# A change to a kernel

A Trainium2 kernel in raw Bass. Each change is traced through the code before it is run; then its result is given, and at the end why.

## The inputs

From the reference program:

~~~python
D_MODEL = 2048
BATCH = 1
SEQ = 256
DEPTH = 1
HEAD_DIM = 128
N_GDN_HEADS = 8
N_MOBA_HEADS = 8
GDN_WIDTH = N_GDN_HEADS * HEAD_DIM
MOBA_WIDTH = N_MOBA_HEADS * HEAD_DIM
MIX_WIDTH = GDN_WIDTH + MOBA_WIDTH
IN_PROJ_WIDTH = 4 * GDN_WIDTH + 2 * N_GDN_HEADS + 3 * MOBA_WIDTH
GDN_CONV = 4
GDN_CHUNK = 64
MOBA_BLOCK = 256
MOBA_TOPK = 3
MOBA_Q_CHUNK = 64
REL_BUCKETS = 32
REL_MAX_DIST = 128
MEM_LEN = 256
N_XATTN_HEADS = 4
XATTN_WIDTH = N_XATTN_HEADS * HEAD_DIM
D_FF = 5632
FFN_CONV = 3
EPS = 1e-6
NEG = -1e30
DEPTH_2 = 2
N_A_LAYERS = max(DEPTH_2 // 2, 1)
N_B_LAYERS = DEPTH_2 - N_A_LAYERS
SSM_EXPAND = 2
D_INNER = SSM_EXPAND * D_MODEL
SSM_HEAD_DIM = 64
SSM_HEADS = D_INNER // SSM_HEAD_DIM
SSM_GROUPS = 8
D_STATE = 128
D_CONV = 4
CHUNK = 128
GN = SSM_GROUPS * D_STATE
CONV_DIM = D_INNER + 2 * GN
D_IN_PROJ = D_INNER + CONV_DIM + SSM_HEADS
ATT_HEAD_DIM = 64
ATT_HEADS = D_MODEL // ATT_HEAD_DIM
KV_HEADS = 4
Q_PER_KV = ATT_HEADS // KV_HEADS
WINDOW = 128
def setup_inputs(seed=0):
    out = dict(first_inputs(seed))
    for name, value in second_inputs(seed + 1).items():
        if name != "x":
            out[name + "_2"] = value
    return out
def setup_inputs(seed=0):
    import zlib
    import numpy as np
    out = dict(_drawn_inputs(seed))
    spreads = {}
    factors = {'gdn_norm_g': 7.437,
     'moba_norm_g': 4.18,
     'xattn_norm_g': 8.0,
     'mem_norm_g': 8.0,
     'ffn_norm_g': 4.477,
     'ffn_conv_b': 6.281,
     'a_conv_b_2': 6.036,
     'a_d_2': 2.733,
     'a_norm_w_2': 64.003,
     'kv_b_2': 8.0,
     'b_q_bias_2': 194.851,
     'b_sinks_2': 36.624}
    for name, (base, spread) in spreads.items():
        noise = np.random.default_rng([zlib.crc32(name.encode()), seed]).standard_normal(out[name].shape)
        drawn = base * np.exp(spread * noise) if base else spread * noise
        out[name] = __import__('jax').numpy.asarray(drawn.astype(out[name].dtype))
    for name, factor in factors.items():
        out[name] = (out[name] * factor).astype(out[name].dtype)
    return out
~~~

## The kernel

This version passes the check below. Parts that the changes do not touch are left out, as marked.

~~~python
import math
from collections import deque
from contextlib import ExitStack
import concourse.bass as bass
from concourse import mybir
import numpy as np
F32 = mybir.dt.float32
F32R = mybir.dt.float32r
I32 = mybir.dt.int32
ACT = mybir.ActivationFunctionType
ALU = mybir.AluOpType
AX = mybir.AxisListType
P = 128
S = 256
# ... lines 15 to 76 left out
    def up(self, *event, also=None, frees=None):
        self.n += 1
        self.at[event] = self.n
        if also is not None:
            self.at[also] = self.n
        if frees is not None:
            self.freed[frees] = (self.name, self.n)
        return self.handle, 1
# ... lines 85 to 88 left out
    def of(self, *event):
        return self.handle, self.counts[self.name][event] if self.counts else 1
class Line:
    def __init__(self, engine):
        self.engine, self.seen = engine, {}
    def wait_ge(self, handle, count):
        if self.seen.get(handle.num, 0) < count:
            self.seen[handle.num] = count
            self.engine.wait_ge(handle, count)
GDN = [None, None, "sq", ["sums", "eg"], None, ["rows", "tv"], None, ["kk", "tt"], None, "l0", None, "a1", "b1", "a2", "b2", "a3", "b3", "a4", "b4",
       "a5", "b5", "a6", "b6", "v0", "st", "xx", "v1", "o", "ns", None, "nr", "lo"]
ATT = ["tb", ["lg", "v"], "sm", "sn", None, "bk", "pv", "ns", "nr", "lo"]
XAT = ["lg", "sn", None, "tr", "o"]
SSM = ["u0", ["cb", "x0", "x1", "ds"], None, ["st", "l0"], "u1", ["yo", "ec", "y0"], None, None, "l1", None, "y1", "sq", None,
       None, "ns", None, "nr", "lo"]
SWA = [None, "rope", None, "lg", "sm", "sn", None, None, None, "bk", None, "pv", "lo"]
GAPS = (1, 2, 1, 2, 2)
BANKS = {
    ("gdn", "sums"): ("S", "D"), ("gdn", "eg"): ("E",), ("gdn", "rows"): ("Q", "K", "B"), ("gdn", "tv"): ("V",), ("gdn", "tt"): ("T",),
    ("gdn", "kk"): ("A", "C"), ("gdn", "l0"): ("0",), ("gdn", "v0"): ("v0",), ("gdn", "st"): ("st",),
    ("gdn", "xx"): ("xx",), ("gdn", "v1"): ("v1",), ("gdn", "o"): ("o",), ("gdn", "ns"): ("ns",),
    ("gdn", "nr"): ("nr",),
    ("att", "v"): ("v",), ("att", "lg"): ("l0", "l1"), ("att", "bk"): ("k0", "k1"), ("att", "pv"): ("o",),
    ("att", "ns"): ("ns",), ("att", "nr"): ("nr",),
    ("xat", "lg"): ("l",), ("xat", "tr"): ("t",), ("xat", "o"): ("o",),
    ("ssm", "cb"): ("c",), ("ssm", "x0"): ("x0",), ("ssm", "x1"): ("x1",), ("ssm", "ds"): ("d",),
    ("ssm", "st"): ("s",), ("ssm", "ec"): ("e",), ("ssm", "yo"): ("y",), ("ssm", "l0"): ("l00", "l01"), ("ssm", "y0"): ("y0",),
    ("ssm", "l1"): ("l10", "l11"), ("ssm", "y1"): ("y1",), ("ssm", "ns"): ("ns",), ("ssm", "nr"): ("nr",),
    ("swa", "lg"): ("l0", "l1"), ("swa", "bk"): ("k0", "k1"), ("swa", "pv"): ("o",),
    ("norm", "sums"): ("s",), ("norm", "rows"): ("r",), ("toep", "t"): ("t",), ("ba", "b"): ("t",),
    ("mem", "tok"): ("t",), ("mem", "rows"): ("r",), ("kvt", "t"): ("t",), ("time", "t"): ("t",),
    ("vd", "t"): ("t",), ("ln", "stat"): ("m", "k"), ("ln", "sub"): ("c",), ("ln", "rows"): ("r",), ("ln", "more"): ("r",),
    ("mid", "s"): ("s",),
}
for l in range(1, 7):
    BANKS["gdn", f"a{l}"] = ("a",) if l == 1 else ("a", "t")
    BANKS["gdn", f"b{l}"] = ("b",)
class Plan:
    def __init__(self):
        self.steps, self.products, self.chunks = [], {}, []
        self.bank, self.before = {}, {}
        self.ring = deque(range(3, 8))
        self.held = {i: None for i in range(8)}
        self.evacs, self.small, self.turn = deque(), deque(), 0
        self.issued = self.split = self.used = 0
        self.late = True
        self.convs = self.gates = self.big = 0
        self.bigs = []
# ... lines 137 to 142 stand in the diff
            self.ring.append(i)
        self.bank[label], self.before[label] = i, self.held[i]
        self.held[i] = label
    def step(self, kind, *what):
        for b in BANKS.get((kind, what[1] if kind == "ln" else what[-1] if what else None), ()):
            self.give_bank((kind, *what, b))
        self.steps.append((kind, *what))
    def slot(self):
        self.turn += 1
        for _ in range(len(self.small)):
            task, names, gap, due = self.small.popleft()
            if self.turn < due:
                self.small.append((task, names, gap, due))
                continue
            for name in names[0] if isinstance(names[0], list) else [names[0]]:
                if name is not None:
                    self.step(*task, *(name if isinstance(name, tuple) else (name,)))
            if names[1:]:
                self.small.append((task, names[1:], gap, self.turn + gap))
        for _ in range(len(self.evacs)):
            key, names = self.evacs.popleft()
            if names[0] is not None:
                self.step(names[0], key)
            if names[1:]:
                self.evacs.append((key, names[1:]))
    def begin(self, task, names, gap=1, first=1):
        self.small.append((task, names, gap, self.turn + first))
# ... lines 170 to 174 left out
    def pump(self, upto):
        while self.split < upto:
            while self.issued < self.split + RAW - 1:
                self.step("issue", self.issued)
                self.issued += 1
            self.step("split", self.split)
            self.split += 1
            while self.issued < self.split + RAW - 1:
                self.step("issue", self.issued)
                self.issued += 1
    def use(self, chunk):
        i = self.used
        self.used += 1
        self.chunks.append(chunk)
        self.pump(i + AHEAD + (not self.late))
        return i
    def more(self, i):
        if self.late:
            self.pump(i + 1 + AHEAD)
    def product(self, key, name, m, src, kt, evac, parts=None, **more):
        parts = parts or [(k, min(k + CK, kt)) for k in range(0, kt, CK)]
        p = self.products[key] = dict(name=name, m=m, src=src, kt=kt, evac=evac, at=0, **more)
        self.number(key, p)
        for k0, k1 in parts:
            i = self.use((name, m, k0, k1, 1))
            if k1 - k0 > 4:
                self.step("half", key, i, k0, k0 + 4, k0, False)
                self.slot()
                self.more(i)
                self.step("half", key, i, k0 + 4, k1, k0, True)
            else:
                self.step("half", key, i, k0, k1, k0, True)
# ... lines 207 to 220 left out
    def evac(self, key, p):
# ... lines 222 to 224 left out
        self.step("evac", key)
        self.low_parts()
        if p["evac"] == "up":
            self.lows.append(("lowup", key[1]))
        v = VERSION.get(key[:-1])
        if v is not None:
            self.lows.append(("xlow", v, key[-1]))
        layer = LAYER.get(key[:-1])
        if layer is not None and 0 < key[-1] < 15:
            self.lows.append(("lnsq", layer, key[-1]))
        if p["evac"] in ("conv", "gate"):
            self.evacs.append((key, [None, "convA", "gateA", "cB"] if p["evac"] == "conv" else [None, "gateA", "cB"]))
        if p["evac"] == "kv" and key[1] > 3:
            self.begin(("kvt", key[1]), ["t"], 1, 2)
        if p["evac"] == "bkv":
            if key[1] < 2:
                self.begin(("kd", key[1]), [None, "rope"])
            else:
                self.begin(("vd", key[1]), [None, None, None, None, "t"])
    def low_parts(self):
        for what in self.lows:
            self.step(*what)
        self.lows = []
    def ln(self, layer):
        self.step("ln", layer, "stat")
        self.step("ln", layer, "sub", 4)
        self.step("ln", layer, "rows")
        self.step("ln", layer, "more")
        self.step("ln", layer, "sub", 6)
        if layer:
            self.step("ln", layer, "sub", 14)
    def three(self, keys, name, src, evac):
        for m, key in enumerate(keys):
            self.products[key] = dict(name=name, m=m, src=src, kt=16, evac=evac, at=0)
            self.number(key, self.products[key])
        first = self.used
        for k0 in (0, CK):
            self.chunks += [(name, m, k0, k0 + CK, 1) for m in range(3)]
# ... lines 263 to 271 stand in the diff
                self.step("half", key, i, k1, k1 + 4, k1 // CK * CK, k1 % CK > 0)
                if k1 % CK:
                    self.pump(i + 5)
                if k1 < 8:
                    self.step("ln", 0, "pair", 2 + k1 // 4 * 3 + n)
                if k1 == 12:
                    self.evac(key, self.products[key])
                self.slot()
    def pair(self, name, m, src, kt):
        i = self.use((name, m, 0, kt, 2))
        bank, prior = self.big % 3, self.bigs[-3]
        for j in range(2):
            key = ("xo", m + j)
            self.products[key] = dict(name=name, m=m + j, src=src, kt=kt, evac="pair", at=j * kt, bank=bank, prior=prior, col=j * S)
            self.step("half", key, i, 0, kt, 0, j == 1)
        self.bigs.append(key)
        self.big += 1
        self.step("two", m)
        self.low_parts()
        self.lows += [("xlow", 2, m), ("xlow", 2, m + 1)]
        self.slot()
    def project(self, key, name, places, kt, parts=None, part=0):
        for m in range(16):
            self.product((key, part, m), name, part * 16 + m, places, kt, "res", parts=parts)
        self.low_parts()
    def norm(self, v, gap=1, first=2):
        self.begin(("norm", v), ["sums", "rows"], gap, first)
# ... lines 299 to 301 left out
SMALL = {
    "gdn": ("sums", "eg", "rows", "tv", "kk", "tt", "l0", "v0", "st", "xx", "v1", "o", "ns", "nr"), "att": ("lg", "v", "bk", "pv", "ns", "nr"),
    "xat": ("lg", "tr", "o"), "ssm": ("cb", "x0", "x1", "ds", "st", "ec", "l0", "l1", "yo", "y0", "y1", "ns", "nr"),
    "swa": ("lg", "bk", "pv"), "norm": ("sums", "rows"), "mem": ("tok", "rows"), "time": ("t",), "mid": ("s",), "toep": ("t",),
    "ba": ("p", "b"), "kvt": ("t",), "vd": ("t",),
}
def small(step):
    kind, name = step[0], step[-1]
# ... lines 310 to 312 left out
def opened(steps):
    places, here, run, last = set(), None, 0, None
    for step in [*steps, ("dt",)]:
        if small(step):
# ... lines 317 to 319 left out
            here, run, last = None, 0, step
        elif step[0] == "half":
            key, k0, k1 = step[1], step[3], step[4]
# ... lines 323 to 328 left out
def make_plan():
    q = Plan()
    q.step("start")
    q.issued = 4
    for k in range(16):
        if k in (4, 10):
            q.step("split", k // 6)
        q.step("xsplit", k)
    for i in range(8):
        if i in (2, 6):
            q.step("split", 2 + i // 6)
        q.step("xsquare", i)
    q.split = 4
    q.held_back = []
    q.begin(("norm", 0), ["sums", "rows"], 2, 7)
    for pr in range(4):
        for nm, base in (("q", 0), ("k", 8), ("v", 16)):
            for j in range(2):
                q.product(("g" + nm, pr, j), "w_in", base + 2 * pr + j, 0, 16, "conv", K=4, cw="gdn_cw", ci=base + 2 * pr + j)
                if pr == 0 and nm == "k" and j == 0:
# ... lines 349 to 352 left out
                    q.give_bank(("ba", "p"))
                    q.step("ba", q.use(("w_ba", 0, 0, 2, 1)), "p")
                    q.begin(("ba",), ["b", "t", "e", "r", "l", "g"])
                if pr == 0 and nm == "v" and j == 1:
                    q.begin(("toep",), ["t", None, None, "copies"])
# ... lines 358 to 377 left out
    for what in ("B", 14), ("B", 15), ("L", 14), ("L", 15):
        q.step("mem", *what)
# ... lines 380 to 408 left out
    for kk in range(0, 16, 8):
        i = q.use(("w_dt", 0, kk, kk + 8, 1))
        for k in (kk, kk + 4):
            q.step("dt", i, k, kk)
# ... lines 413 to 444 left out
    for j in range(8):
        q.step("ln", 1, "pair", j)
    q.step("finish")
    n = len(q.chunks)
    q.steps = [s for s in q.steps if s[0] not in ("issue", "split") or s[1] < n + (s[0] == "split")]
# ... lines 450 to 471 left out
def program(nc, d, out, plan, counts, released):
# ... lines 473 to 512 left out
    def T1(i):
        return t1s[:, i, :]
# ... lines 515 to 526 left out
    def bank(*label):
        return banks[plan.bank[label]]
# ... lines 529 to 535 left out
    pe_prod, pe_chunk, pe_norm, pe_ba, pe_toep = (signal("pe_" + n) for n in ("prod", "chunk", "norm", "ba", "toep"))
    pe_gdn, pe_att, pe_mem, pe_xat, pe_dt, pe_ssm, pe_kv, pe_swa, pe_ln = (
        signal("pe_" + n) for n in ("gdn", "att", "mem", "xat", "dt", "ssm", "kv", "swa", "ln"))
    act_w, act_x, act_sq, act_cv, act_os, act_ba, act_toep = (
        signal("act_" + n) for n in ("w", "x", "sq", "cv", "os", "ba", "toep"))
    act_gdn, act_att, act_mem, act_xat, act_dt, act_ssm, act_rot, act_kv, act_swa, act_ln, act_res = (
        signal("act_" + n) for n in ("gdn", "att", "mem", "xat", "dt", "ssm", "rot", "kv", "swa", "ln", "res"))
    dve_w, dve_x, dve_ev, dve_cv, dve_os, dve_ba, dve_norm = (
        signal("dve_" + n) for n in ("w", "x", "ev", "cv", "os", "ba", "norm"))
    dve_gdn, dve_att, dve_mem, dve_xat, dve_dt, dve_ssm, dve_rot, dve_kv, dve_swa, dve_ln = (
# ... lines 546 to 549 left out
    def emptied(label):
        before = plan.before[label]
# ... lines 552 to 555 left out
    def x_last(v):
        return plan.last_of[v]
    conv_keys = [k for k, p in plan.products.items() if p["evac"] == "conv"]
    gate_keys = [k for k, p in plan.products.items() if p["evac"] in ("conv", "gate")]
    def chunk_n(i):
        name, m, k0, k1, nm = plan.chunks[i]
# ... lines 562 to 566 left out
    def places_of(key):
        return plan.products[key]["src"]
# ... lines 569 to 595 left out
    def moving(key, k):
        src = plan.products[key]["src"]
# ... lines 598 to 624 left out
    def tensor(pe):
# ... lines 626 to 643 left out
        def in_two(to, weights, x, first):
            mm(to[:, 0:P], weights, x[:, 0:P], start=first, stop=False)
            mm(to[:, P:S], weights, x[:, P:S], start=False, stop=False)
        def half_of(key, i, k0, k1, c0, last):
            p = plan.products[key]
# ... lines 649 to 655 left out
            for k in range(k0, k1):
# ... lines 657 to 664 left out
                if (key, k) in plan.opened:
# ... lines 666 to 674 left out
        def ba(*what):
            if what[-1] == "p":
                i = what[0]
                to = free(("ba", "p"))[0:16, 0:S]
# ... lines 679 to 687 left out
                m.then_inc(*pe_prod.up("ba", also=("chunk", i)))
            elif what[-1] == "b":
                to = free(("ba", "b", "t"))
# ... lines 691 to 693 left out
        def toep(name):
# ... lines 695 to 698 left out
            to = free(("toep", "t", "t"))
# ... lines 700 to 1020 left out
        def mid(layer, *name):
            if name[0] == "s":
                to = free(("mid", layer, "s", "s"))
                w.wait_ge(*pool_acc.of("mid", layer, 15))
                mm(to[:, 0:S], ones, ACC[:, :], start=True, stop=True).then_inc(
                    *pe_ln.up("mid", layer))
        def ln(layer, name, m=None):
            if name == "stat":
                last, squares, square = XT[:, 15, :], T1(6), T1(3)
                to = free(("ln", layer, name, "m"))
                w.wait_ge(*pool_acc.of("ln", layer, 14))
                mm(to[:, 0:S], ones, ACC[:, :], start=True, stop=False)
                w.wait_ge(*dve_ev.of(("bo", 1, 15) if layer else ("so", 3, 15)))
                mm(to[:, 0:S], ones, last, start=False, stop=True).then_inc(*pe_ln.up("mean", layer))
                to = free(("ln", layer, name, "k"))
                for c in range(2):
                    mm(to[:, c:c + 1], ACC[:, quarter(c)], ones[:, 0:1], start=True, stop=False)
                    mm(to[:, c:c + 1], last[:, quarter(c)], ones[:, 0:1], start=False, stop=True)
                w.wait_ge(*dve_ln.of("sqs", layer, 14))
                w.wait_ge(*act_ln.of("sq", layer, 15))
                for c in range(2):
                    mm(to[:, 2 + c:3 + c], squares[:, quarter(c)], ones[:, 0:1], start=True, stop=False)
                    m = mm(to[:, 2 + c:3 + c], square[:, quarter(c)], ones[:, 0:1], start=False, stop=True)
                m.then_inc(*pe_ln.up("cols", layer))
            elif name == "sub":
                to = free(("ln", layer, name, m, "c"))
                w.wait_ge(*dve_ln.of("mu", layer))
                for j in range(2):
                    mm(to[:, half(j)], ident, XT[:, m + j, :], start=True, stop=False)
                    last = mm(to[:, half(j)], ident, T1(7), start=False, stop=True)
                last.then_inc(*pe_ln.up("sub", layer, m))
            elif name in ("rows", "more"):
                to = free(("ln", layer, name, "r"))
                w.wait_ge(*pool_ln.of("r", layer))
                rows(to, SM(21), 2).then_inc(*pe_ln.up(name, layer))
        def vd(m, name):
            to = free(("vd", m, "t", "t"))
            w.wait_ge(*dve_ev.of(("bkv", m)))
            transposed(to, [T1(m)[:, 0:P], T1(m)[:, P:S]]).then_inc(*pe_kv.up("b", m))
        def swa(ti, name):
            kv = ti // 4
            q2 = T1(6 + ti % 2)
            lg, pt = (T2(1 + 4 * (ti % 4)), T2(2 + 4 * (ti % 4))), (T2(3 + 4 * (ti % 4)), T2(4 + 4 * (ti % 4)))
            if name == "lg":
                w.wait_ge(*pool_swa.of("q2", ti))
                w.wait_ge(*ld_kd[kv].of(1))
                for h in range(2):
                    hs = slice(64 * h, 64 * h + 64)
                    to = free(("swa", ti, "lg", f"l{h}"))
                    mm(to[:, 0:P], q2[hs, 0:P], KM[hs, kv, 0:P], start=True, stop=True)
                    mm(to[:, P:3 * P], q2[hs, P:S], KM[hs, kv, :], start=True, stop=True).then_inc(
                        *pe_swa.up("lg", ti, h))
            elif name == "bk":
                for h in range(2):
                    to = free(("swa", ti, "bk", f"k{h}"))
                    w.wait_ge(*(act_swa if h else dve_swa).of("sn", ti, h))
                    transposed(to, [lg[h][:, quarter(i)] for i in range(3)]).then_inc(*pe_swa.up("bk", ti, h))
            elif name == "pv":
                to = free(("swa", ti, "pv", "o"))
                w.wait_ge(*act_swa.of("pt", ti, 1))
                w.wait_ge(*act_kv.of("b", 3))
                for h in range(2):
                    o = to[64 * h:64 * h + 64, 0:S]
                    vc = slice(64 * (kv % 2), 64 * (kv % 2) + 64)
                    mm(o, VM[:, kv // 2, 0, vc], pt[h][:, 0:S], start=True, stop=False)
                    m = mm(o[:, P:S], VM[:, kv // 2, 1, vc], pt[h][:, S:3 * P], start=False, stop=True)
                m.then_inc(*pe_swa.up("o", ti))
        does = {"half": half_of, "ba": ba, "toep": toep, "norm": norm, "gdn": gdn, "att": att, "mem": mem,
                "kvt": kvt, "xat": xat, "dt": dt, "time": time, "ssm": ssm, "mid": mid, "ln": ln, "vd": vd, "swa": swa}
        for kind, *what in plan.steps:
            if kind in does:
                does[kind](*what)
    @block.scalar
# ... lines 1094 to 1101 stand in the diff
                w.wait_ge(*pe_prod.of("chunk", i - HL))
            act.activation(WH[:, s, 0:n], WR[:, r, 0:n], ACT.Copy).then_inc(*act_w.up(i))
        def x_high(v, k):
            if v:
                w.wait_ge(*pe_prod.of(x_last(v - 1)))
            act.activation(XH[:, k, :], XT[:, k, :], ACT.Copy, scale=pc(SPLIT_G[v], k)).then_inc(*act_x.up(v, k))
        def square_place(v, k):
            return T1(9 if k == 15 else 4 + k % 2)
        def x_square(v, k):
            if 2 <= k < 15:
                w.wait_ge(*pool_acc.of(v, k - 2))
            if k == 15:
                w.wait_ge(*(pe_norm.of("sums", 1) if v > 1 else pe_ba.of("b")))
            act.activation(square_place(v, k), XT[:, k, :], ACT.Square).then_inc(*act_sq.up(v, k))
        def xsplit(k):
            w.wait_ge(*ld_par.of("par"))
            w.wait_ge(*ld_x[k // 4].of(0))
            x_high(0, k)
        def xsquare(i):
            act.activation(h2(T2(8 + i)), XT[:, 2 * i:2 * i + 2, :], ACT.Square).then_inc(*act_sq.up(0, i))
        def store(stage, i, source):
            reader = os_reader(stage, i)
            if reader:
                w.wait_ge(*pe_prod.of(reader))
            act.activation(OS(os_place(stage, i))[0], source, ACT.Copy).then_inc(*act_os.up(stage, i))
        def ba(*what):
            name = what[-1]
            beta, sb_, sc = SM(0), SM(11), SM(12)
            if name == "t":
                to = bank("ba", "b", "t")[:, 0:2 * P].rearrange("p (c x) -> p x c", c=2)
# ... lines 1132 to 1143 left out
        def toep(name):
# ... lines 1145 to 1147 left out
            act.activation(T2(17)[0:8, 0:384], bank("toep", "t", "t")[0:8, 0:384], ACT.Copy).then_inc(
                *act_toep.up("t", frees=("toep", "t", "t")))
        def conv_a(key):
            p = plan.products[key]
# ... lines 1152 to 1158 left out
            if key[0][0] == "g":
                act.activation(y, b[:, at], ACT.Copy, scale=tap).then_inc(*act_cv.up("y", key))
# ... lines 1161 to 1169 left out
        def gate_a(key):
            p = plan.products[key]
# ... lines 1172 to 1178 left out
        def gdn(pr, name):
# ... lines 1180 to 1195 left out
            elif name[0] == "a":
# ... lines 1197 to 1200 left out
                act.activation(blocks(pm, l, 0), packed(from_bank(name, "a")[:, 0:S], l), ACT.Copy).then_inc(
                    *act_gdn.up("pm", pr, l, frees=("gdn", pr, name, "a")))
                if l > 1:
                    w.wait_ge(*pe_gdn.of("t", pr, l - 1))
                    act.activation(blocks(T2(TT), l - 1, 1), blocks(from_bank(name, "t")[:, :], l - 1, 1),
                                   ACT.Copy).then_inc(*act_gdn.up("TT", pr, l - 1, frees=("gdn", pr, name, "t")))
            elif name in ("v0", "st", "v1"):
# ... lines 1208 to 1211 left out
                act.activation(place, from_bank(name, name)[:, 0:S], ACT.Copy).then_inc(
# ... lines 1213 to 1220 left out
        def att(pr, name):
            q, k, v, vt, *lg = (T2(i) for i in SETS[pr % 2])
            if name == "v":
# ... lines 1224 to 1229 left out
                act.activation(vt, bank("att", pr, "v", "v")[:, :], ACT.Copy).then_inc(
# ... lines 1231 to 1239 left out
            elif name == "sn":
                m = SM(14 + 2 * (pr % 2) + 1)
                w.wait_ge(*dve_att.of("inv", pr, 1))
                act.activation(lg[1][:, 0:P], lg[1][:, 0:P], ACT.Copy, scale=m[:, 8:9])
                act.activation(lg[1][:, P:3 * P], lg[1][:, P:3 * P], ACT.Copy, scale=m[:, 9:10]).then_inc(
                    *act_att.up("sn", pr, 1))
            elif name == "bk":
                w.wait_ge(*pe_att.of("lg", pr, 1))
                for j, pt in enumerate((q, k)):
                    w.wait_ge(*pe_att.of("bk", pr, j))
                    act.activation(pt[:, 0:384], bank("att", pr, "bk", f"k{j}")[:, 0:384], ACT.Copy).then_inc(
# ... lines 1251 to 1258 left out
        def mem(*what):
# ... lines 1260 to 1267 left out
            if name == "B":
# ... lines 1269 to 1272 left out
                act.activation(OS(MPLACE[k])[0], mem_tile(k), ACT.Copy, scale=pc("mem_g", k)).then_inc(
                    *act_os.up("mem", k))
        def kvt(m, name):
            w.wait_ge(*pe_kv.of("x", m))
            act.activation(VM[:, m - 4, :, :].rearrange("p a b -> p (a b)"), bank("kvt", m, "t", "t")[:, 0:S],
                           ACT.Copy).then_inc(*act_kv.up("x", m, frees=("kvt", m, "t", "t")))
        def xat(h, name):
# ... lines 1280 to 1286 left out
            elif name == "tr":
                w.wait_ge(*pe_xat.of("tr", h))
                act.activation(T2(4 + h), bank("xat", h, "tr", "t")[:, :], ACT.Copy).then_inc(
# ... lines 1290 to 1311 left out
        def evac(key):
# ... lines 1313 to 1321 left out
            if key[0] == "wg":
# ... lines 1323 to 1326 left out
                act.activation(T1(8), banks[plan.products[key]["bank"]][:, 0:S], ACT.Tanh, scale=0.5).then_inc(
# ... lines 1328 to 1339 left out
        def ssm(g, name):
# ... lines 1341 to 1347 left out
            elif name == "st":
                w.wait_ge(*pe_ssm.of("st", g))
                act.activation(T2(XSC), bank("ssm", g, "st", "s")[:, :], ACT.Copy).then_inc(
# ... lines 1351 to 1359 left out
            elif name == "yo":
                if g:
                    w.wait_ge(*dve_os.of("ssm", 4 * g - 1))
                for i in range(4):
                    y = T2(YY[i // 2])[:, half(i % 2)]
                    w.wait_ge(*pool_ssm.of("d", g, i))
                    act.activation(y, (xs0, xs1)[i // 2][:, half(i % 2)], ACT.Copy, scale=SM(14 + i)[:, 0:1]).then_inc(
# ... lines 1367 to 1371 left out
                    w.wait_ge(*pe_ssm.of("ns", g - 1))
                for c in range(2):
                    w.wait_ge(*pe_ssm.of("l", g, name[1], c))
                    act.activation(T2(GU[c]), bank("ssm", g, name, f"{name}{c}")[:, :], ACT.Exp).then_inc(
                        *act_ssm.up("gu", g, name[1], c, frees=("ssm", g, name, f"{name}{c}")))
            elif name == "sq":
                w.wait_ge(*pe_ssm.of("y", g, 1))
                for hq in range(2):
                    w.wait_ge(*dve_ssm.of("y3", g, hq))
                    act.activation(T2(GU[hq]), T2(YY[hq]), ACT.Square).then_inc(*act_ssm.up("sq", g, hq))
            elif name == "nr":
                for i in range(4):
                    w.wait_ge(*dve_ssm.of("y4", g, i))
                    store("ssm", 4 * g + i, T2(YY[i // 2])[:, half(i % 2)])
        def rot(name):
            if name[0] == "s":
                which = int(name[1])
                w.wait_ge(*dve_rot.of("c", which))
                act.activation(turned[:, half(which)], turned[:, half(which)], ACT.Sin).then_inc(*act_rot.up(which))
        def ln_square(layer, key):
            m = key[-1]
            w.wait_ge(*dve_ev.of(key))
            if m == 0:
                w.wait_ge(*dve_os.of(*(("swa", 15) if layer else ("ssm", 31))))
            if m > 3:
                w.wait_ge(*dve_ln.of("sqs", layer, max(m - 4, 1)))
            act.activation(T1(m % 4), XT[:, m, :], ACT.Square).then_inc(*act_ln.up("sq", layer, m))
        def ln(layer, name, j=None):
            if name == "more":
                w.wait_ge(*pe_ln.of("more", layer))
                w.wait_ge(*(pool_swa.of("q2", 15) if layer else act_rot.of(1)))
                act.activation(T1(9), bank("ln", layer, "more", "r")[:, 0:S], ACT.Copy).then_inc(
                    *act_ln.up("more", layer, frees=("ln", layer, "more", "r")))
            if name != "pair":
                return
            for m in (2 * j, 2 * j + 1):
                bias = pc("ln_b", 16 * layer + m)
                w.wait_ge(*dve_ln.of("b", layer, m))
                if layer or m % 2:
                    act.activation(XT[:, m, :], XT[:, m, :], ACT.Identity, bias=bias).then_inc(*act_ln.up("x", layer, m))
                if layer == 0:
                    w.wait_ge(*pe_prod.of(x_last(3)))
                    if m % 2:
                        w.wait_ge(*act_ln.of("x", 0, m))
                        act.activation(XH[:, m, :], XT[:, m, :], ACT.Copy).then_inc(*act_x.up(4, m))
                    else:
                        act.activation(XH[:, m, :], XT[:, m, :], ACT.Identity, bias=bias).then_inc(*act_x.up(4, m))
        def mid(layer, *name):
            if name[0] == "x":
                m = name[1]
                w.wait_ge(*(pool_x if m % 2 else dve_x).of(4, m))
                if m % 2:
                    act.activation(XT[:, m, :], XT[:, m, :], ACT.Copy, scale=ALPHA).then_inc(*act_res.up("x4", m))
                else:
                    w.wait_ge(*pool_ln.of("b2"))
                    act.activation(XT[:, m, :], XT[:, m, :], ACT.Identity, scale=ALPHA, bias=SM(22)[:, m:m + 1]).then_inc(
                        *act_res.up("x4", m))
        def vd(m, name):
            w.wait_ge(*pe_kv.of("b", m))
            w.wait_ge(*pe_ssm.of("l", 7, "1", 1))
            act.activation(VM[:, m - 2, :, :].rearrange("p a b -> p (a b)"), bank("vd", m, "t", "t")[:, 0:S],
                           ACT.Copy).then_inc(*act_kv.up("b", m, frees=("vd", m, "t", "t")))
        def swa(ti, name):
            lg, pt = (T2(1 + 4 * (ti % 4)), T2(2 + 4 * (ti % 4))), (T2(3 + 4 * (ti % 4)), T2(4 + 4 * (ti % 4)))
            if name == "sm":
                for h in range(2):
                    m = SM(2 * (ti % 4) + h)
                    w.wait_ge(*dve_swa.of("neg", ti, h))
                    act.activation(lg[h][:, 0:P], lg[h][:, 0:P], ACT.Exp, bias=m[:, 2:3], accum_out=m[:, 4:5]).then_inc(
                        *act_swa.up("e0", ti, h))
                    act.activation(lg[h][:, P:3 * P], lg[h][:, P:3 * P], ACT.Exp, bias=m[:, 3:4],
                                   accum_out=m[:, 5:6]).then_inc(*act_swa.up("e1", ti, h))
                    act.activation(m[:, 6:8], m[:, 2:4], ACT.Exp, bias=pc("sinks", 2 * ti + h)).then_inc(
                        *act_swa.up("e2", ti, h))
            elif name == "sn":
                m = SM(2 * (ti % 4) + 1)
                w.wait_ge(*dve_swa.of("inv", ti, 1))
                act.activation(lg[1][:, 0:P], lg[1][:, 0:P], ACT.Copy, scale=m[:, 8:9])
                act.activation(lg[1][:, P:3 * P], lg[1][:, P:3 * P], ACT.Copy, scale=m[:, 9:10]).then_inc(
                    *act_swa.up("sn", ti, 1))
            elif name == "bk":
                if ti > 3:
                    w.wait_ge(*pe_swa.of("o", ti - 4))
                for h in range(2):
                    w.wait_ge(*pe_swa.of("bk", ti, h))
                    act.activation(pt[h][:, 0:384], bank("swa", ti, "bk", f"k{h}")[:, 0:384], ACT.Copy).then_inc(
                        *act_swa.up("pt", ti, h, frees=("swa", ti, "bk", f"k{h}")))
# ... lines 1459 to 1465 stand in the diff
            if kind in does:
                does[kind](*what)
    @block.vector
    def vector(dve):
        w = Line(dve)
        def split(i):
            if i:
                low(i - 1)
        def low(i):
            n, r, s = chunk_n(i), i % RAW, i % HL
            w.wait_ge(*act_w.of(i))
            dve.tensor_tensor(WL[:, s, 0:n], WR[:, r, 0:n], WH[:, s, 0:n].bitcast(F32), ALU.subtract).then_inc(
                *dve_w.up(i))
        def x_low(v, k):
            w.wait_ge(*act_x.of(v, k))
            dve.scalar_tensor_tensor(XL[:, k, :], XT[:, k, :], pc(SPLIT_G[v], k), XH[:, k, :].bitcast(F32),
                                     ALU.mult, ALU.subtract).then_inc(*dve_x.up(v, k))
        def xsplit(k):
            w.wait_ge(*ld_par.of("par"))
            x_low(0, k)
        def store(stage, i, source):
            w.wait_ge(*act_os.of(stage, i))
            h, l = OS(os_place(stage, i))
            dve.tensor_tensor(l, source, h.bitcast(F32), ALU.subtract).then_inc(*dve_os.up(stage, i))
# ... lines 1490 to 1504 left out
        def ba(*what):
# ... lines 1506 to 1509 left out
            if name == "b":
                w.wait_ge(*dve_norm.of("rb", 0))
                w.wait_ge(*pe_prod.of("ba"))
                b1 = T1(9)
                dve.tensor_tensor(b1[0:16, :], bank("ba", "p")[0:16, 0:S], RB[0:16, :], ALU.mult).then_inc(
                    *dve_ba.up("b1", frees=("ba", "p")))
            elif name == "t":
                to = bank("ba", "b", "t")[:, 0:2 * P].rearrange("p (c x) -> p x c", c=2)
                w.wait_ge(*act_ba.of("beta"))
                dve.tensor_scalar(beta, beta, 0.5, 0.5, ALU.mult, ALU.add).then_inc(*dve_ba.up("beta"))
                dve.tensor_tensor(hc(sa), to[:, 8:16, :], bc(pc("dt_b", 0, 8), 2), ALU.add).then_inc(
                    *dve_ba.up("dt", frees=("ba", "b", "t")))
# ... lines 1522 to 1529 left out
        def xsquare(i):
# ... lines 1531 to 1550 left out
        def conv_a(key):
            p = plan.products[key]
# ... lines 1553 to 1561 left out
        def conv_b(key):
            n = plan.products[key]["n"]
# ... lines 1564 to 1587 left out
        def centred(name, part, m):
            layer = 0 if name == "so" else 1
            w.wait_ge(*dve_ln.of("mid", layer))
            w.wait_ge(*pool_acc.of("mid", layer, 15))
            dve.tensor_tensor(XT[:, m, :], XT[:, m, :], RB[:, :] if layer else T1(7), ALU.subtract).then_inc(
                *dve_ln.up("mid", layer, m))
        def evac(key):
            p = plan.products[key]
# ... lines 1596 to 1620 left out
            elif kind == "res":
# ... lines 1622 to 1633 left out
                elif name == "so":
                    if key[1] == 0:
                        w.wait_ge(*dve_dt.of("x3", m))
                    elif key[1] == 1:
                        w.wait_ge(*dve_ln.of("mid", 0, m))
                    else:
                        w.wait_ge(*dve_ev.of(("so", key[1] - 1, m)))
                elif key[1] == 0:
                    w.wait_ge(*dve_ln.of("mid", 1, m))
# ... lines 1643 to 1664 left out
            elif kind == "bkv":
                m = key[1]
                w.wait_ge(*pe_ln.of("cols", 0))
# ... lines 1668 to 1682 left out
        def two(m):
# ... lines 1684 to 1689 left out
            dve.tensor_tensor(pair, pair, h2(banks[plan.products["xo", m]["bank"]][:, :]), ALU.add).then_inc(
# ... lines 1691 to 1703 left out
                dve.tensor_scalar(SM(GB)[:, 0:8], from_bank("S")[:, 0:8], 0.25, 1e-6, ALU.mult, ALU.add).then_inc(
                    *dve_gdn.up("ms", pr, frees=releases("S")))
# ... lines 1706 to 1717 left out
                dve.tensor_scalar(SM(B5)[:, 0:4], beta, 0.5, None, ALU.mult).then_inc(*dve_gdn.up("b5", pr))
# ... lines 1719 to 1877 left out
        def time(*what):
# ... lines 1879 to 1892 left out
            elif what[0] == "t":
# ... lines 1894 to 1901 left out
                dve.tensor_copy(rates[0].bitcast(F32R), steps).then_inc(*dve_dt.up("high"))
                w.wait_ge(*dve_dt.of("high"))
# ... lines 1904 to 1906 left out
                dve.tensor_scalar(ACC[:, :], RB[:, :], ALPHA, None, ALU.mult).then_inc(*dve_dt.up("rows"))
# ... lines 1908 to 2027 left out
        def ln_squares(layer, m):
            w.wait_ge(*act_ln.of("sq", layer, m))
            if m == 1:
                w.wait_ge(*(pe_swa.of("lg", 15, 1) if layer else pe_dt.of("t")))
            else:
                w.wait_ge(*dve_ln.of("sqs", layer, m - 1))
            dve.tensor_tensor(T1(6), T1(6) if m > 1 else T1(0), T1(m % 4), ALU.add).then_inc(*dve_ln.up("sqs", layer, m))
        def mid(layer, *name):
            mu = RB[:, :] if layer else T1(7)
            if name[0] == "s":
                w.wait_ge(*pe_ln.of("mid", layer))
                dve.tensor_scalar(mu, bank("mid", layer, "s", "s")[:, 0:S], 1.0 / 2048, None, ALU.mult).then_inc(
                    *dve_ln.up("mid", layer, frees=("mid", layer, "s", "s")))
        def ln(layer, name, j=None):
            mu = T1(7)
            def centred(m):
                pair = XT[:, m:m + 2, :]
                dve.tensor_tensor(pair, pair, rep(mu, 2), ALU.add).then_inc(*dve_ln.up("sub", layer, m))
            def x_low(m):
                w.wait_ge(*act_x.of(4, m))
                dve.scalar_tensor_tensor(XL[:, m, :], XT[:, m, :], pc("ln_b", m), XH[:, m, :].bitcast(F32), ALU.add,
                                         ALU.subtract).then_inc(*dve_x.up(4, m))
            if name == "stat":
                w.wait_ge(*pe_ln.of("mean", layer))
                if layer:
                    w.wait_ge(*pe_swa.of("lg", 15, 1))
                dve.tensor_scalar(mu, bank("ln", layer, "stat", "m")[:, 0:S], -1.0 / 2048, None, ALU.mult).then_inc(
                    *dve_ln.up("mu", layer, frees=("ln", layer, "stat", "m")))
                w.wait_ge(*pool_acc.of("ln", layer, 14))
                w.wait_ge(*act_ln.of("sq", layer, 15))
                w.wait_ge(*dve_ln.of("mu", layer))
                centred(0)
                w.wait_ge(*pe_ln.of("cols", layer))
                mean, var = SM(20)[:, 0:2], SM(20)[:, 2:4]
                dve.tensor_scalar(SM(20)[:, 0:4], bank("ln", layer, "stat", "k")[:, 0:4], 1.0 / 2048, None,
                                  ALU.mult).then_inc(*dve_ln.up("cols", layer, frees=("ln", layer, "stat", "k")))
                w.wait_ge(*dve_ln.of("cols", layer))
                dve.tensor_tensor(mean, mean, mean, ALU.mult).then_inc(*dve_ln.up("mean2", layer))
                w.wait_ge(*dve_ln.of("mean2", layer))
                dve.tensor_tensor(var, var, mean, ALU.subtract).then_inc(*dve_ln.up("var", layer))
                w.wait_ge(*dve_ln.of("var", layer))
                dve.tensor_scalar(var, var, 0.0, 1e-5, ALU.max, ALU.add).then_inc(*dve_ln.up("ms", layer))
                centred(2)
                centred(8)
# ... lines 2072 to 2089 stand in the diff
                    x_low(2 * j)
        def rope(source, *who):
            w.wait_ge(*act_rot.of(1))
            if len(rope_users) > 0:
                w.wait_ge(*pool_swa.of(*rope_users[-1]))
            rope_users.append(who)
            for a in range(0, P, 64):
                for i, o in ((a, a + 32), (a + 32, a)):
                    last = dve.tensor_tensor(T1(9)[o:o + 32, :], source[i:i + 32, :], turned[i:i + 32, 0:S], ALU.mult)
                    last.then_inc(*dve_swa.up("u", o, *who))
        rope_users = []
        def kd(m, name):
            w.wait_ge(*dve_ev.of(("bkv", m)))
            rope(T1(m), "k", m)
        def swa(ti, name):
            lg = T2(1 + 4 * (ti % 4)), T2(2 + 4 * (ti % 4))
            if name == "rope":
                w.wait_ge(*dve_ev.of(("wq", ti)))
                rope(T1(4 + ti % 2), "q2", ti)
            elif name == "lg":
                if ti > 3:
                    w.wait_ge(*pe_swa.of("bk", ti - 4, 1))
                else:
                    w.wait_ge(*pe_ln.of("cols", 0))
                for h in range(2):
# ... lines 2115 to 2140 left out
        does = {"split": split, "xsplit": xsplit, "xsquare": xsquare, "ba": ba, "norm": norm, "convA": conv_a, "cB": conv_b, "gdn": gdn,
                "att": att, "mem": mem, "xat": xat, "evac": evac, "two": two, "xlow": x_low, "lowup": store_up, "time": time, "ssm": ssm, "rot": rot, "mid": mid, "lnsq": ln_squares, "ln": ln,
                "kd": kd, "swa": swa}
        for kind, *what in plan.steps:
            if kind in does:
                does[kind](*what)
    @block.gpsimd
    def gpsimd(pool):
        w = Line(pool)
        mult, add = ALU.mult, ALU.add
# ... lines 2151 to 2160 left out
        def xsquare(i):
# ... lines 2162 to 2194 left out
        def add_mid(layer, m):
            w.wait_ge(*(act_res.of("x4", m) if layer else dve_ev.of(("so", 0, m))))
            if m == 0:
                w.wait_ge(*(pe_ln.of("cols", 0) if layer else dve_dt.of("x3", 15)))
# ... lines 2199 to 2205 left out
        def add_x(layer, key):
# ... lines 2207 to 2210 left out
            if m == 0:
                w.wait_ge(*pe_ln.of("mid", layer))
                pool.tensor_copy(ACC[:, :], XT[:, 0, :]).then_inc(*pool_acc.up("ln", layer, 0))
            else:
                w.wait_ge(*pool_acc.of("ln", layer, m - 1))
                pool.tensor_tensor(ACC[:, :], ACC[:, :], XT[:, m, :], add).then_inc(*pool_acc.up("ln", layer, m))
# ... lines 2217 to 2222 left out
        def evac(key):
            p = plan.products[key]
# ... lines 2225 to 2342 left out
                pool.tensor_tensor(T2(GU[0]), T2(GU[0]), T2(GU[1]), add).then_inc(*pool_ssm.up("both", g))
# ... lines 2344 to 2353 left out
        def ln(layer, name, j=None):
            def centred(layer, m):
                pair = XT[:, m:m + 2, :]
                pool.tensor_tensor(pair, pair, rep(T1(7), 2), add).then_inc(*pool_ln.up("sub", layer, m))
            if name == "stat":
# ... lines 2359 to 2361 left out
                w.wait_ge(*dve_ln.of("ms", layer))
                power(SM(21), SM(20)[:, 2:4], 2).then_inc(*pool_ln.up("r", layer))
                w.wait_ge(*dve_ln.of("mu", layer))
                w.wait_ge(*act_ln.of("sq", layer, 15))
# ... lines 2366 to 2386 left out
        def swa(ti, name):
            if name == "rope":
                w.wait_ge(*dve_ev.of(("wq", ti)))
                w.wait_ge(*(pe_swa.of("lg", ti - 2, 1) if ti > 1 else dve_ln.of("b", 0, 15)))
                rope(T1(4 + ti % 2), T1(6 + ti % 2), "q2", ti)
        does = {"xsquare": xsquare, "norm": norm, "evac": evac, "gdn": gdn, "att": att, "mem": mem,
                "two": two, "ssm": ssm, "mid": mid, "ln": ln, "kd": kd, "swa": swa}
        for kind, *what in plan.steps:
            if kind in does:
                does[kind](*what)
    @block.sync
    def sync(sp):
        w = Line(sp)
        def issue(i):
            name, m, k0, k1, nm = plan.chunks[i]
# ... lines 2402 to 2427 left out
        def toep(name):
# ... lines 2429 to 2435 left out
        def att(pr, name):
            if name == "tb":
                for j in range(2):
# ... lines 2439 to 2443 left out
                    sp.dma_start(T1(2 * (pr % 2) + j), d["toep"](2 * pr + j)).then_inc(*ld_tb[j].land(pr))
# ... lines 2445 to 2463 left out
        def finish():
            for j in range(8):
                w.wait_ge(*act_ln.of("x", 1, 2 * j + 1))
# ... lines 2467 to 2469 left out
        does = {"start": start, "issue": issue, "toep": toep, "att": att, "mem": mem, "kd": kd,
                "finish": finish}
        for kind, *what in plan.steps:
            if kind in does:
                does[kind](*what)
# ... lines 2475 to 2479 left out
def parts(w, n):
    return np.concatenate([tiles(x) for x in np.split(w, n, axis=0)])
# ... lines 2482 to 2489 left out
def lay(x):
# ... lines 2491 to 2496 left out
    ba = w_in[:, 4096:4112].reshape(16, P, 16).transpose(1, 0, 2)
    o["w_ba"] = np.ascontiguousarray(ba.reshape(1, P, 2, P))
# ... lines 2499 to 2529 left out
def kernel(**inputs):
# ... lines 2531 to 2533 left out
    plan = make_plan()
    def build(counts, released):
# ... lines 2536 to 2539 left out
        rows = nc.dram_tensor("rows", (P, 8 * 384), F32, kind="Internal")
        d["rows"] = rows.ap()
        d["toep"] = lambda h: bass.AP(rows, h * 384 + 127, [[8 * 384 - 1, P], [1, S]])
        out = nc.dram_tensor("out", (P, 16, S), F32, kind="ExternalOutput").ap()
        return nc, program(nc, d, out, plan, counts, released)
# ... lines 2545 to 2549 left out
~~~

## The check

Each version is built for the chip and then run in the instruction-level simulator with its race detector on. The run must end, and the outputs must be finite and agree with the reference within bounds. A version can fail by a data race, a semaphore race, a deadlock, NaN or inf, wrong values, a read of memory that it has not written, or a refusal by the build. The simulator fills memory that was never written with NaN and refuses most reads of bytes that still belong to an earlier tile.

## Change 1, to the kernel above

~~~diff
--- before.py
+++ after.py
@@ -137,6 +137,7 @@
         self.held_back = None
         self.lows = []
         self.last_of = {}
+        self.later = None
     def give_bank(self, label, keep=False):
         i = self.ring.popleft()
         if not keep:
@@ -263,9 +264,11 @@
         self.used += 6
         self.pump(first + 3)
         self.ln(0)
+        self.later = first + 3
         self.pump(first + 4)
         for j in range(2):
             self.step("ln", 0, "pair", j)
+        self.step("high", self.later)
         for k1 in range(0, 16, 4):
             for n, key in enumerate(keys):
                 i = first + 3 * (k1 // CK) + n
@@ -1094,8 +1097,9 @@
     def scalar(act):
         w = Line(act)
         def split(i):
-            if i == len(plan.chunks):
-                return
+            if i not in (plan.later, len(plan.chunks)):
+                high(i)
+        def high(i):
             n, r, s = chunk_n(i), i % RAW, i % HL
             w.wait_ge(*ld_raw[r].of(i))
             if i >= HL:
@@ -1459,7 +1463,7 @@
             elif name == "pv":
                 w.wait_ge(*dve_swa.of("o", ti))
                 store("swa", ti, T1(ti % 4))
-        does = {"split": split, "xsplit": xsplit, "xsquare": xsquare, "ba": ba, "toep": toep,
+        does = {"split": split, "high": high, "xsplit": xsplit, "xsquare": xsquare, "ba": ba, "toep": toep,
                 "convA": conv_a, "gateA": gate_a, "gdn": gdn, "att": att, "mem": mem, "kvt": kvt, "xat": xat,
                 "evac": evac, "two": two, "time": time, "ssm": ssm, "rot": rot, "mid": mid, "ln": ln, "vd": vd, "swa": swa}
         for kind, *what in plan.steps:
@@ -2072,18 +2076,17 @@
             elif name == "pair":
                 w.wait_ge(*pe_ln.of("rows", layer))
                 rstd = bank("ln", layer, "rows", "r")[:, 0:S]
-                if j > 1:
-                    w.wait_ge(*act_ln.of("more", layer))
-                    rstd = T1(9)
                 for m in (2 * j, 2 * j + 1):
                     if 2 * j in ((4, 6, 14) if layer else (4, 6)):
                         w.wait_ge(*pe_ln.of("sub", layer, 2 * j))
+                        w.wait_ge(*act_ln.of("more", layer))
+                        rstd = T1(9)
                         x, frees = bank("ln", layer, "sub", 2 * j, "c")[:, half(m % 2)], ("ln", layer, "sub", 2 * j, "c")
                     else:
                         w.wait_ge(*(pool_ln if 2 * j in (10, 12) else dve_ln).of("sub", layer, 2 * j))
                         x, frees = XT[:, m, :], ("ln", layer, "rows", "r")
                     dve.scalar_tensor_tensor(XT[:, m, :], x, pc("ln_g", 16 * layer + m), rstd, ALU.mult, ALU.mult).then_inc(
-                        *dve_ln.up("b", layer, m, frees=frees if m in ((3, 5, 7, 15) if layer else (3, 5, 7)) else None))
+                        *dve_ln.up("b", layer, m, frees=frees if m in ((5, 7, 15) if layer else (5, 7, 15)) else None))
                 if j == 5 and layer == 0:
                     centred(14)
                 if layer == 0:
~~~

### Trace

1. Hunks, in order.
 - `Plan.__init__`: new field `self.later = None`.
 - `three`: sets `self.later = first + 3` after `self.ln(0)` and adds `self.step("high", self.later)` after layer-0 pairs 0 and 1.
 - `scalar.split`: runs `high(i)` unless `i` is `plan.later` or `len(plan.chunks)`. The body (WR to WH, `act_w.up(i)`) becomes `high`.
 - Scalar `does`: gains `"high"`.
 - Vector `ln` "pair": the `more` wait and `rstd = T1(9)` now apply only to pairs whose x comes from a "sub" bank. Other pairs read rstd from the PSUM "rows" bank. The release set changes from {3,5,7} to {5,7,15} for layer 0, and from {3,5,7,15} to {5,7,15} for layer 1.

2. Does every engine still see a sound order for chunk `first + 3`? By `pump(first + 3)` the plan holds the splits up to `first + 2`. `pump(first + 4)` then emits `("split", first + 3)`. ScalarE now skips it, while VectorE runs `low(i - 1)`, that is `low(first + 2)`, whose `act_w.of(first + 2)` was incremented earlier in ScalarE's stream. Then come pairs 0 and 1, then `high(first + 3)`. The next split is `first + 4`, emitted by `pump(i + 5)` at k1 = 4, n = 0 (i = first). That step gives `low(first + 3)` on VectorE and `high(first + 4)` on ScalarE, so `act_w.up` still runs in chunk order and counts keep their meaning.

3. Does TensorE need chunk `first + 3` before it is made? Its index is `first + 3 * (k1 // CK) + n`. The loop over `(0, CK)` covering 16 tiles gives CK = 8. At k1 = 0 and 4 TensorE uses `first`..`first + 2`; at k1 = 8, n = 0 it first uses `first + 3`. High is emitted before the loop and low at k1 = 4, n = 0, so both are earlier. Chunk `first + 2` has its low from step 2. Closed.

4. Can the delayed high form a cycle? It now follows ScalarE's pairs 0 and 1, which wait on `dve_ln.of("b", 0, m)` for m = 0..3 and on `pe_prod.of(x_last(3))`. Those b values need "rows" on TensorE, the `r` of Pool, the `centred` results of VectorE and earlier products. No printed line in that chain waits on `act_w` of `first + 3`; VectorE's `low(first + 3)` is after both pairs in its stream.
 High also waits on `("chunk", i - HL)`. Were HL 3, that would be chunk `first`, complete only after k1 = 4, which needs XH tiles 4 to 7 from pairs 2 and 3, later in ScalarE's stream. The old position was earlier still and would have had the same cycle, so for the passing program HL exceeds 3 and the waited chunk is at most `first - 1`, a chunk used before this loop. Moving the step later adds no dependency on pairs 0 and 1 there. Closed.

5. The raw ring: after `split = first + 4`, issues reach at most `first + 2 + RAW`, which reuses the slot of chunk `first + 2`. The slot of `first + 3` is refilled by issue `first + 3 + RAW`, emitted after split `first + 4`, which carries `low(first + 3)`. The body of `issue` is left out, but its order in the plan allows its wait on that low to be met. The delayed ScalarE read of WR is ordered before that low by `w.wait_ge(*act_w.of(i))`.

6. Does the new step kind upset the plan? `step("high", n)` looks up `("high", n)` in BANKS and gets an empty tuple. Other engines dispatch only kinds in their `does`. The final filter touches only "issue" and "split"; `later` is far below `len(plan.chunks)` because products follow. The printed plan gives "high" to ScalarE alone. Closed.

7. Which rstd does each pair read? `rstd` is set fresh per call.
 - Layer 0: pairs 0, 1, 4, 5, 6, 7 use the rows bank; pairs 2 and 3 use T1(9).
 - Layer 1: pairs 0, 1, 4, 5, 6 use the rows bank; pairs 2, 3, 7 use T1(9).
 Both hold the same row: TensorE's `name in ("rows", "more")` branch runs the same `rows(to, SM(21), 2)`, and ScalarE copies the second into T1(9). Values agree.

8. Is any operand pair illegal? The Trainium skill's PSUM page says a VectorE instruction takes at most one tensor input from PSUM, the second reading as zeros. When x is a "sub" bank, rstd is T1(9) in SBUF; when rstd is PSUM, x is `XT[:, m, :]`. Each instruction has one PSUM input. `pc("ln_g", ...)` is a per-partition scalar, which that page does not count. Legal.

9. Does T1(9) get read before written? In pair 2, `w.wait_ge(*act_ln.of("more", layer))` stands just before `rstd = T1(9)`. Pairs 3 and 7 wait again. The later overwrite of T1(9) by `rope` is on VectorE behind the pairs, and the last layer-0 read (m = 7) is now no later than before. Pairs 4 and above lose the wait but come after pair 2 in the same stream. Closed.

10. The rows bank lives longer. Who takes it next in layer 0? With the ring starting at r0: stat m r0, stat k r1, sub 4 r2, rows r3, more r4, sub 6 r0. Next allocations take r1, r2, then r3. Its release is recorded at m = 15, where x is XT and `frees` is `("ln", 0, "rows", "r")`; m = 15 is the last reader in VectorE's order. A reuser therefore waits for `b 15`, and a TensorE write cannot collide with the reads.

11. Can that wait deadlock? `ln` pairs run at 2 + k1 // 4 * 3 + n, so pairs 2, 3, 4 at k1 = 0 and 5, 6, 7 at k1 = 4. Bank users produced by the bkv evacuations (`vd`) and by `swa` "lg" begin at k1 = 12 or later, after pair 7, and TensorE's k1 = 12 halves already need x tiles 12 to 15. A third ring allocation by k1 = 4 would be needed for a cycle; the calls around `three` are left out, but ssm bank work and layer 0's mid bank work feed layer 0 and must precede its `stat`. No printed task supplies three such banks.

12. Layer 1: m = 15 has x from sub 14, so its frees names that bank, and rows is never released. Is it ever awaited? Allocation order: m r0, k r1, sub 4 r2, rows r3, more r4, sub 6 r0, sub 14 r1. Then only pairs and `finish` follow, neither taking a bank. `emptied` looks up only the previous holder of a bank being taken, so the missing entry is not asked for. Releases at 5, 7 and 15 match subs 4, 6 and 14; sub 6 and sub 14 wait on stat m and stat k, released by "mu" and "cols". Closed.

13. Does the longer read of the rows bank meet another engine? ScalarE's "more" reads its own bank, r4. The sub banks are r2, r0 and r1. Product accumulators lie outside the ring where printed (`self.big % 3` against ring 3..7). No collision.

14. Weighing: no fault found. The riskiest new access is the read of the layer-0 rows bank up to m = 15; it closes on `frees` at m = 15 together with TensorE's wait through `plan.before`. The remaining doubt lies in the left-out allocations around `three`. The forecast is that this version passes.

Verdict before the run: it passes the check (chance of passing: 90 in 100).

### Result

The version passed the check. It also gave the right result on a Trainium2 chip.

## Why change 1 passed

A near version failed with a data race:

~~~text
PsumBankConflict: PSUM bank conflict (core 0): Activation READ(b5) and the earlier DVE READ(b5) both use PSUM bank 5, partitions 0-31, and nothing orders them: the earlier instruction is DVE instruction #2249 and engine Activation is only synchronized with DVE instructions through #2244.
[cut]
~~~

From that version to this one:

~~~diff
--- before.py
+++ after.py
@@ -118,5 +118,5 @@
     ("norm", "sums"): ("s",), ("norm", "rows"): ("r",), ("toep", "t"): ("t",), ("ba", "b"): ("t",),
     ("mem", "tok"): ("t",), ("mem", "rows"): ("r",), ("kvt", "t"): ("t",), ("time", "t"): ("t",),
-    ("vd", "t"): ("t",), ("ln", "stat"): ("m", "k"), ("ln", "sub"): ("c",), ("ln", "rows"): ("r",),
+    ("vd", "t"): ("t",), ("ln", "stat"): ("m", "k"), ("ln", "sub"): ("c",), ("ln", "rows"): ("r",), ("ln", "more"): ("r",),
     ("mid", "s"): ("s",),
 }
@@ -251,4 +251,5 @@
         self.step("ln", layer, "sub", 4)
         self.step("ln", layer, "rows")
+        self.step("ln", layer, "more")
         self.step("ln", layer, "sub", 6)
         if layer:
@@ -1052,5 +1053,5 @@
                     last = mm(to[:, half(j)], ident, T1(7), start=False, stop=True)
                 last.then_inc(*pe_ln.up("sub", layer, m))
-            elif name == "rows":
+            elif name in ("rows", "more"):
                 to = free(("ln", layer, name, "r"))
                 w.wait_ge(*pool_ln.of("r", layer))
@@ -1401,9 +1402,9 @@
             act.activation(T1(m % 4), XT[:, m, :], ACT.Square).then_inc(*act_ln.up("sq", layer, m))
         def ln(layer, name, j=None):
-            if name == "rows":
-                w.wait_ge(*pe_ln.of("rows", layer))
+            if name == "more":
+                w.wait_ge(*pe_ln.of("more", layer))
                 w.wait_ge(*(pool_swa.of("q2", 15) if layer else act_rot.of(1)))
-                act.activation(T1(9), bank("ln", layer, "rows", "r")[:, 0:S], ACT.Copy).then_inc(
-                    *act_ln.up("rows", layer))
+                act.activation(T1(9), bank("ln", layer, "more", "r")[:, 0:S], ACT.Copy).then_inc(
+                    *act_ln.up("more", layer, frees=("ln", layer, "more", "r")))
             if name != "pair":
                 return
@@ -2079,5 +2080,5 @@
                     if 2 * j in ((4, 6, 14) if layer else (4, 6)):
                         w.wait_ge(*pe_ln.of("sub", layer, 2 * j))
-                        w.wait_ge(*act_ln.of("rows", layer))
+                        w.wait_ge(*act_ln.of("more", layer))
                         rstd = T1(9)
                         x, frees = bank("ln", layer, "sub", 2 * j, "c")[:, half(m % 2)], ("ln", layer, "sub", 2 * j, "c")
~~~

The easiest break was the rstd row being read by two engines. VectorE pairs 0 and 1 of each layer, and now later non-"sub" pairs too, read `rstd = bank("ln", layer, "rows", "r")[:, 0:S]`, while ScalarE copies rstd into T1(9). In the near version that copy read `bank("ln", layer, "rows", "r")` as well. VectorE waited for `act_ln.of("rows", layer)` only from pair 2, and ScalarE waited only for TensorE's rows and for `q2` or `act_rot`. Neither engine was ordered against the other for pair 0, nor, in layer 1, for pair 1. The message reports such a pair: DVE READ(b5) #2249 and Activation READ(b5), synchronized only through #2244. It names no layer or source line, so the pair-0/1 reads against the copy are the likely match.

The passing version has TensorE write the row twice: `("ln", "more"): ("r",)` takes its own bank, and ScalarE reads only `bank("ln", layer, "more", "r")`. The rule comes from the message and from the Trainium skill's PSUM page, where ScalarE and VectorE reads of one bank and quadrant collide. The longer hold on the rows bank in layer 0 is covered by `frees` at m = 15. The delayed `high` keeps chunk order and precedes `low(first + 3)`.

The trace in hindsight. Step 13 decided it: ScalarE's "more" reads its own bank, r4, while VectorE reads r3. Step 14 ranked the rows bank's reuse as the riskiest access instead; the near version broke on the sharing that step 13 closes. Step 9 is false where it says "Pairs 4 and above lose the wait": in layer 1, pair 7 has 2 * j = 14 in `(4, 6, 14)` and keeps it. Steps 4, 5, 11 and 13 rest partly on left-out lines (the value of HL, the body of `issue`, the bank calls around `three`, product banks). The pass and the chip result settle those doubts for this schedule.

To carry over. When a change makes VectorE read a PSUM bank directly while ScalarE copies the same row, check that the two reads use different banks or are ordered by a semaphore, since two reads of one bank and quadrant also collide.
